# A change to a kernel

A Trainium2 kernel in raw Bass. Each change is traced through the code before it is run; then its result is given, and at the end why.

## The inputs

From the reference program:

~~~python
D_MODEL = 1024
BATCH = 1
SEQ = 1024
DEPTH = 1
RET_HEADS = 4
RET_DK = 128
RET_DV = 256
GLA_HEADS = 4
GLA_DK = 128
GLA_DV = 256
GLA_GATE_RANK = 16
GLA_GATE_NORMALIZER = 16.0
CHUNK = 128
N_BRANCHES = 2
N_EXPERTS = 16
EC_CAPACITY_FACTOR = 2
D_FF = 2816
ROPE_THETA = 10000.0
NORM_EPS = 1e-6
RET_QK = RET_HEADS * RET_DK
RET_V = RET_HEADS * RET_DV
GLA_QK = GLA_HEADS * GLA_DK
GLA_V = GLA_HEADS * GLA_DV
IN_SPLITS = (RET_QK, RET_QK, RET_V, RET_V,
             GLA_QK, GLA_QK, GLA_V, GLA_V, 2 * GLA_GATE_RANK,
             N_BRANCHES * D_MODEL)
D_IN = sum(IN_SPLITS)
kernel_name = 'hybrid_retention_gla_ec_moe_encoder'
_drawn_inputs = setup_inputs
def setup_inputs(seed: int = 0) -> dict:
    key = jax.random.key(seed)
    ks = jax.random.split(key, 24)
    L, D = DEPTH, D_MODEL
    f32 = jnp.float32
    def dense(k, shape, fan_in):
        return jax.random.normal(k, shape, f32) * fan_in ** -0.5
    def gain(k, shape):
        return 1.0 + 0.02 * jax.random.normal(k, shape, f32)
    gamma0 = 1.0 - 2.0 ** (-5.0 - np.arange(RET_HEADS))
    logit0 = jnp.asarray(np.log(gamma0) - np.log1p(-gamma0), f32)
    return {
        'x': jax.random.normal(ks[0], (BATCH, SEQ, D), f32),
        'positions': jnp.broadcast_to(jnp.arange(SEQ, dtype=jnp.int32), (BATCH, SEQ)),
        'norm_mix': gain(ks[1], (L, D)),
        'w_in': dense(ks[2], (L, D, D_IN), D),
        'ret_decay_fwd': logit0 + 0.05 * jax.random.normal(ks[3], (L, RET_HEADS), f32),
        'ret_decay_bwd': logit0 + 0.05 * jax.random.normal(ks[4], (L, RET_HEADS), f32),
        'ret_norm': gain(ks[5], (L, RET_V)),
        'gla_gate_w_fwd': dense(ks[6], (L, GLA_GATE_RANK, GLA_QK), GLA_GATE_RANK),
        'gla_gate_b_fwd': 0.1 * jax.random.normal(ks[7], (L, GLA_QK), f32),
        'gla_gate_w_bwd': dense(ks[8], (L, GLA_GATE_RANK, GLA_QK), GLA_GATE_RANK),
        'gla_gate_b_bwd': 0.1 * jax.random.normal(ks[9], (L, GLA_QK), f32),
        'gla_norm': gain(ks[10], (L, GLA_V)),
        'w_branch_ret': dense(ks[11], (L, RET_V, D), RET_V),
        'w_branch_gla': dense(ks[12], (L, GLA_V, D), GLA_V),
        'w_out': dense(ks[13], (L, D, D), D),
        'norm_ffn': gain(ks[14], (L, D)),
        'w_router': dense(ks[15], (L, D, N_EXPERTS), D),
        'w_gate': dense(ks[16], (L, N_EXPERTS, D, D_FF), D),
        'w_up': dense(ks[17], (L, N_EXPERTS, D, D_FF), D),
        'w_down': dense(ks[18], (L, N_EXPERTS, D_FF, D), D_FF),
        'norm_final': gain(ks[19], (D,)),
    }
def setup_inputs(seed=0):
    import zlib
    import numpy as np
    out = dict(_drawn_inputs(seed))
    spreads = {}
    factors = {'ret_norm': 5.868,
     'gla_gate_b_fwd': 4.179,
     'gla_gate_b_bwd': 4.279,
     'gla_norm': 6.069,
     'norm_ffn': 3.961,
     'norm_final': 2.833}
    for name, (base, spread) in spreads.items():
        noise = np.random.default_rng([zlib.crc32(name.encode()), seed]).standard_normal(out[name].shape)
        drawn = base * np.exp(spread * noise) if base else spread * noise
        out[name] = jnp.asarray(drawn.astype(out[name].dtype))
    for name, factor in factors.items():
        out[name] = (out[name] * factor).astype(out[name].dtype)
    return out
~~~

## The kernel

This version passes the check below. Parts that the changes do not touch are left out, as marked.

~~~python
import itertools
from contextlib import ExitStack
import numpy as np
import concourse.bass as bass
from concourse import mybir
ALU = mybir.AluOpType
ACT = mybir.ActivationFunctionType
F32 = mybir.dt.float32
F32R = mybir.dt.float32r
I32 = mybir.dt.int32
U32 = mybir.dt.uint32
AX_X = mybir.AxisListType.X
P = 128
SEQ = 1024
D = 1024
NT = SEQ // P
KC = D // P
HEADS = 4
# ... lines 19 to 21 left out
EXPERTS = 16
D_FF = 2816
CAPACITY = 2 * SEQ // EXPERTS
# ... lines 25 to 31 left out
C_IDENT, C_AHEAD, C_BEHIND, C_ROW = 0, 128, 256, 384
# ... lines 33 to 53 left out
class Chain:
    def __init__(self, eng, sem):
        self.eng, self.sem, self.base, self.n = eng, sem, 0, 0
    def start(self, base=0):
        self.base, self.n = base, 0
    def mark(self, ins):
        self.n += 1
        ins.then_inc(self.sem, 1)
    def wait(self):
        self.eng.wait_ge(self.sem, self.base + self.n)
    def link(self, ins):
        self.mark(ins)
        self.wait()
# ... lines 67 to 79 left out
def mixer(nc, sems, x_in, x, consts, norm_mix, w_in, decay, ret_norm, positions, gate_w, gate_b, gla_norm, w_branches,
          w_out, norm_ffn, w_router, cst, store, affinity, sums, x_mid, h_mid):
    HD, SLOTS, RAW = 2 * HEADS, 3, 2
    GROUPS = ((0, 1), (1, 2), (2, 4), (4, NT))
    MID_GROUPS = ((0, 2), (2, 4), (4, 6), (6, 7), (7, 8))
    HALF = SEQ // 2
# ... lines 86 to 89 left out
    def middle_of(hd):
# ... lines 91 to 98 left out
        if hd == HEADS - 1:
            low = [("L", 0, 0), ("L", 0, 1)]
# ... lines 101 to 146 left out
    nth_work = {u: n for n, u in enumerate(works)}
# ... lines 148 to 150 left out
    for n, s in enumerate(slot_of):
# ... lines 152 to 154 left out
    nth_lit = {u: n for n, u in enumerate(lit)}
    with ExitStack() as ctx:
        sb = lambda n, s, d=F32: ctx.enter_context(nc.sbuf_tensor(f"m_{n}", s, d))
        sem = lambda n: sems.enter_context(nc.semaphore(f"m_{n}"))
        psum = lambda n, s: ctx.enter_context(nc.psum_tensor(f"m_{n}", s, F32))
        hT = [sb(f"hT{k}", [P, KC, SEQ], F32R) for k in range(2)]
        hT_at = nc.sbuf_base - 8 * KC * SEQ
# ... lines 162 to 165 left out
        lit_sb = sb("lit", [P, 4, HALF])
        stage = sb("stage", [P, 4, HALF])
        stage_at = nc.sbuf_base - 4 * 4 * HALF
# ... lines 169 to 172 left out
        router = sb("router", [P, KC, EXPERTS])
# ... lines 174 to 182 left out
        logit = sb("logit", [P, NT, EXPERTS])
        peak = sb("peak", [P, 3, NT])
        proj = [psum(f"proj{b}", [P, HALF]) for b in range(2)]
        work = [psum(f"work{b}", [P, HALF]) for b in range(2)]
# ... lines 187 to 193 left out
        qk_raw = at("qk_raw", area_at, 0, [P, 2, SEQ])
        swapped_sb = at("swapped", area_at, 0, [P, 4, HALF])
        curve = at("curve", area_at, 2048, [P, 2, SEQ])
        tmp = at("tmp", area_at, 4096, [P, 2, SEQ])
        qd = at("qd", area_at, 6144, [P, 2, SEQ])
        kd = at("kd", area_at, 8192, [P, 2, SEQ])
        qw = at("qw", area_at, 10240, [P, 2, SEQ])
# ... lines 201 to 206 left out
        oT = [at(f"oT{k}", area_at, 16384 + 2048 * k, [P, 2, SEQ], F32R) for k in range(2)]
# ... lines 208 to 211 left out
        pos_i = at("pos_i", area_at, 10240, [P, SEQ], I32)
        merged = at("merged", area_at, 0, [P, KC, SEQ])
        mT = [at(f"mT{k}", area_at, 8192 * k, [P, KC, SEQ], F32R) for k in range(2)]
        gla_sum = at("gla_sum", area_at, 16384, [P, 4, HALF])
# ... lines 216 to 219 left out
        low_rank = store[0:33, :]
        gate_all = (cst[0:33, C_AHEAD:C_AHEAD + HEADS * DK], gate_back[:])
        ident = cst[:, C_IDENT:C_IDENT + P]
# ... lines 223 to 275 left out
        mid_rooted = sem("mid_rooted")
        h_normed = sem("h_normed")
        routed = sem("routed")
        x_stored = sem("x_stored")
        h_stored = [sem(f"h_stored{i}") for i in range(4)]
        stored = [(x_stored, 16 * NT)] + [(s, 16 * (NT // 4)) for s in h_stored]
# ... lines 282 to 287 stand in the diff
            return proj[nth_unit[u] % 2]
        def work_bank(u):
            return work[nth_work[u] % 2]
        def wait_proj(eng, u):
            eng.wait_ge(proj_done, nth_unit[u] + 1)
        def wait_work(eng, u):
            eng.wait_ge(work_done, nth_work[u] + 1)
# ... lines 295 to 298 left out
        def proj_took(ins, u):
            ins.then_inc(proj_taken[nth_unit[u] % 2], 1)
        def work_took(ins, u):
            ins.then_inc(work_taken[nth_work[u] % 2], 1)
        def wait_slot_free(eng, n):
            if freed_by[n] is None:
                if slot_of[n] == SLOTS:
                    for i in range(4):
                        eng.wait_ge(summed[i], 16 * 4 * HD)
                return
            kind, hd, i = blocks[freed_by[n]]
            if kind == "A":
                last = max(k for k, (w, _) in enumerate(qk_order(hd)) if w == i)
# ... lines 312 to 332 left out
        def _(sp):
            w = w_in[0].rearrange("(c p) n -> p c n", p=P)
            def load(n):
# ... lines 336 to 342 left out
                elif kind == "E":
                    src = w_branches[b][0][h * DV:(h + 1) * DV, i * HALF:(i + 1) * HALF
                                           ].rearrange("(c p) n -> p c n", p=P)
                elif kind == "O":
                    c = 1 if hd == 2 else 0
                    src = w_out[0][2 * P * i:2 * P * (i + 1), c * HALF:(c + 1) * HALF
# ... lines 349 to 360 left out
                with nc.allow_non_contiguous_dma(reason="128-byte rows of the gate's low rank"):
                    sp.dma_start(dst, src).then_inc(w_loaded[n % RAW], 16)
            sp.dma_start(cst[:, 0:P], consts[:, 0:P]).then_inc(gain_in, 16)
            with nc.allow_non_contiguous_dma(reason="a column of gains"):
# ... lines 365 to 370 left out
            sp.dma_start(pos_i[:], positions.to_broadcast([P, SEQ])).then_inc(table_in, 16)
            for k in range(2):
                sp.dma_start(lg[:, k, :], decay[k].to_broadcast([P, HEADS])).then_inc(table_in, 16)
            for b, gain in enumerate((ret_norm, gla_norm)):
                sp.dma_start(gains[b][:], gain).then_inc(small_in, 16)
            sp.dma_start(router[:], w_router[0].rearrange("(c p) n -> p c n", p=P)).then_inc(small_in, 16)
            with nc.allow_non_contiguous_dma(reason="a column of gains"):
# ... lines 378 to 386 left out
        def _(pool):
            def add_sum(hd, u):
# ... lines 389 to 391 left out
                dst = sums[hd // HEADS][j, :, half * HALF:(half + 1) * HALF]
                if hd % HEADS:
                    pool.wait_ge(summed[n % 4], 16 * ((n - 16) // 4 + 1))
                    pool.dma_start(dst, stage[:, n % 4], accum_op=ALU.add).then_inc(summed[n % 4], 16)
# ... lines 396 to 405 left out
            for hd in range(HD - 1):
# ... lines 407 to 409 left out
            for j in range(KC):
                if j == 0:
                    pool.wait_ge(keys_weighted, 2 * HEADS)
                if j == 4:
                    wait_work(pool, ("K", HD - 1, 3))
                if j == 6:
                    pool.wait_ge(out_done, NT * HD)
                pool.dma_start(merged[:, j, :], sums[0][j]).then_inc(r_in[j], 16)
            for u in range(16):
                add_sum(HD - 1, u)
            wait_sums(HD - 1)
            wait_proj(pool, ("E", HD - 1, 15))
# ... lines 422 to 433 left out
        def _(act):
            chain = Chain(act, act_chain)
            split = itertools.count()
            def split_high():
# ... lines 438 to 441 left out
                nc.scalar.activation(w_part[s][0][:, 0:width], w_raw[n % RAW][:, 0:width], ACT.Copy).then_inc(w_high, 1)
# ... lines 443 to 506 left out
            def high_of_flip(hd, i):
# ... lines 508 to 510 left out
                nc.scalar.activation(oT[0][:, i // 2, at], lit_sb[:, n % 4], ACT.Copy).then_inc(o_high, 1)
            def take_keys(hd):
                for i in range(2):
# ... lines 514 to 516 left out
                    for k in range(2):
                        ins = nc.scalar.activation(kw[:, 4 * i:4 * i + 4, k, :], src, ACT.Copy,
                                                   scale=cols[:, hd, k:k + 1])
                    work_took(ins, u)
            def read_gate(hd, i):
# ... lines 522 to 525 left out
                ins = nc.scalar.activation(tmp[:, i // 2, (i % 2) * HALF:(i % 2) * HALF + HALF], work_bank(u)[:], ACT.Abs)
# ... lines 527 to 530 left out
                else:
                    ins.then_inc(z_read, 1)
# ... lines 533 to 580 left out
            chain.link(nc.scalar.activation(lt[:, 0], lg[:], ACT.Abs))
            chain.link(nc.scalar.activation(lt[:, 0], lt[:, 0], ACT.Exp, scale=-1.0))
# ... lines 583 to 588 left out
            nc.scalar.activation(dec_ret[:], lt[:, 3], ACT.Exp, scale=float(P))
            for k in range(2):
                nc.scalar.activation(cols[:, :, k], lt[:, 3, k, :], ACT.Exp, scale=cst[:, C_COL + k:C_COL + k + 1])
            for h in range(HEADS):
                for k in range(2):
                    ins = nc.scalar.activation(rows[:, h, k, :], cst[:, C_ROW + k * P:C_ROW + (k + 1) * P], ACT.Exp,
                                               scale=lt[:, 3, k, h:h + 1])
            ins.then_inc(act_tables, 1)
            act.wait_ge(angles_done, 1)
            nc.scalar.activation(curve[:], curve[:], ACT.Sin).then_inc(act_tables, 1)
            for hd in range(HD):
# ... lines 600 to 630 left out
                for u in middle_of(hd):
# ... lines 632 to 635 left out
                    elif u[0] == "L":
                        at = slice(u[2] * HALF, (u[2] + 1) * HALF)
                        wait_proj(act, u)
                        proj_took(nc.scalar.activation(low_rank[0:2 * RANK, at], proj_bank(u)[0:2 * RANK, :], ACT.Copy), u)
                    elif u[0] == "Z":
# ... lines 641 to 643 left out
                if HEADS <= nxt < HD:
                    chain.wait()
                    chain.link(nc.scalar.activation(tmp[:], tmp[:], ACT.Exp, scale=-1.0))
# ... lines 647 to 658 left out
            for u in TAIL:
                if u[0] == "R":
                    light(u)
                else:
                    take_sum(HD - 1, u[2])
                if u == ("E", HD - 1, 0):
                    high_of_flip(HD - 1, 3)
                for _ in range(REFILL.get(u, 0)):
                    split_high()
            def high_of_merged(i):
                act.wait_ge(gated, i + 1)
                at = slice((i % 2) * HALF, (i % 2) * HALF + HALF)
                nc.scalar.activation(mT[0][:, i // 2, at], gla_sum[:, i % 4], ACT.Copy).then_inc(m_high, 1)
# ... lines 672 to 678 left out
            def square_mid(t, c):
# ... lines 680 to 682 left out
                nc.scalar.activation(lit_sb[:, 0], x_t[:, t, c * HALF:(c + 1) * HALF], ACT.Square,
                                     accum_out=stat[:, c, t:t + 1]).then_inc(mid_squared, 1)
            def copy_x(t, c):
# ... lines 686 to 689 left out
                work_took(nc.scalar.activation(xT_sb[:, t % 4, c * HALF:(c + 1) * HALF], work_bank(u)[:], ACT.Copy), u)
# ... lines 691 to 705 left out
                square_mid(t, 0)
            for t in range(NT):
                square_mid(t, 1)
                copy_x(t, 1)
                if t + 2 < NT:
                    copy_x(t + 2, 0)
# ... lines 712 to 723 stand in the diff
            split = itertools.count()
            def split_low():
                n = next(split)
                s, width = slot_of[n], block_width(n)
                dve.wait_ge(w_high, n + 1)
                nc.vector.tensor_tensor(w_part[s][1][:, 0:width], w_raw[n % RAW][:, 0:width],
                                        w_part[s][0][:, 0:width], ALU.subtract).then_inc(w_split, 1)
            def root_of_x(g):
                at = slice(*GROUPS[g])
                dve.wait_ge(x_squared, GROUPS[g][1])
                nc.vector.tensor_scalar(stat[:, 3, at], stat[:, 0, at], 1.0 / D, EPS, ALU.mult, ALU.add
# ... lines 735 to 740 left out
            def h_low_of(t):
                for half in range(2):
# ... lines 743 to 745 left out
                    work_took(nc.vector.tensor_tensor(hT[1][at], work_bank(u)[:].rearrange("p (c n) -> p c n", n=P),
                                                      hT[0][at], ALU.subtract), u)
            def rope_first(w):
# ... lines 749 to 753 left out
                chain.link(nc.vector.tensor_tensor(other, other, curve[:, 1, :], ALU.mult))
                nc.vector.tensor_tensor(dst, dst, other, ALU.add).then_inc(roped, 2)
            def rope(hd, i):
                u = ("A", hd, i)
                w, half = qk_order(hd)[i]
                at = slice(half * HALF, half * HALF + HALF)
# ... lines 760 to 763 left out
                chain.link(nc.vector.tensor_tensor(swapped_sb[:, i, :], swapped_sb[:, i, :], curve[:, 1, at], ALU.mult))
                wait_proj_taken(dve, u)
                nc.vector.tensor_tensor(dst, dst, swapped_sb[:, i, :], ALU.add).then_inc(roped, 1)
            def step_state(hd, i):
                u = ("S", hd, i)
                wait_work(dve, u)
                src, back = work_bank(u), NT - 2 - i
# ... lines 771 to 777 left out
                nc.vector.scalar_tensor_tensor(out=states[:, 0, i, :], in0=states[:, 0, i - 1, :], scalar=d_f,
                                               in1=src[:, 0:DV], op0=ALU.mult, op1=ALU.add)
                work_took(nc.vector.scalar_tensor_tensor(out=states[:, 1, back, :], in0=states[:, 1, back + 1, :],
                                                         scalar=d_b, in1=src[:, DV:2 * DV], op0=ALU.mult,
                                                         op1=ALU.add), u)
            def take_scores(hd, part):
                if is_ret(hd):
                    if part == 0:
                        for i in range(2):
                            u = ("Q", hd, i)
                            wait_work(dve, u)
                            work_took(nc.vector.tensor_tensor(probs_of(hd)[:, 4 * i:4 * i + 4, :],
                                                              work_bank(u)[:].rearrange("p (n i) -> p n i", i=P),
# ... lines 791 to 793 left out
                for i in (2 * part, 2 * part + 1):
                    u = ("Q", hd, i)
                    wait_work(dve, u)
                    src = work_bank(u)[:].rearrange("p (n w i) -> p n w i", n=2, w=2)
                    for k, c in enumerate((C_UPTO, C_AFTER)):
                        mask = cst[:, c:c + P].bitcast(U32).unsqueeze(1).to_broadcast([P, 2, P])
                        ins = nc.vector.copy_predicated(probs_of(hd)[:, 2 * i:2 * i + 2, :], mask, src[:, :, k, :])
                        if k == 0:
                            chain.link(ins)
                    work_took(ins, u)
# ... lines 804 to 807 left out
            def fold_gate(hd, i):
                u = ("Z", hd, i)
# ... lines 810 to 812 left out
                work_took(nc.vector.tensor_scalar(curve[:, i // 2, (i % 2) * HALF:(i % 2) * HALF + HALF], work_bank(u)[:],
                                                  0.0, 1.0 / GATE_NORMALIZER, ALU.min, ALU.mult), u)
            def log_gate(hd):
                dve.wait_ge(decay_logs, hd - HEADS + 1)
                chain.link(nc.vector.scalar_tensor_tensor(out=tmp[:], in0=tmp[:], scalar=-1.0 / GATE_NORMALIZER, in1=curve[:],
                                                          op0=ALU.mult, op1=ALU.add))
            def sum_gate(k):
                one = cst[:, C_ONE:C_ONE + 1].to_broadcast([P, P])
                for n in range(NT):
                    to, of = curve[:, k, n * P:(n + 1) * P], tmp[:, k, n * P:(n + 1) * P]
                    if k:
                        to, of = to[:, ::-1], of[:, ::-1]
                    ins = nc.vector.tensor_tensor_scan(to, one, of, 0.0, ALU.mult, ALU.add)
                chain.mark(ins)
# ... lines 827 to 842 left out
            def weigh_rows(hd):
# ... lines 844 to 846 left out
                for k in range(2):
                    ins = nc.vector.tensor_tensor(qw[:, k, :].rearrange("p (n i) -> p n i", i=P),
                                                  qd[:, 0, :].rearrange("p (n i) -> p n i", i=P),
                                                  rows[:, hd:hd + 1, k, :].to_broadcast([P, NT, P]), ALU.mult)
                ins.then_inc(q_weighted, 1)
            def head_stats(hd):
                for n in range(NT):
# ... lines 854 to 856 left out
                    chain.mark(nc.vector.bn_stats(bn[:, n, :], out[:, n, :]))
# ... lines 858 to 861 left out
                if is_ret(hd):
                    nc.vector.tensor_scalar(small[:, 0, :], mv[:, :, 1], EPS, None, ALU.add).then_inc(squares_done, 1)
# ... lines 864 to 868 left out
            def head_norm(hd):
                dve.wait_ge(rooted, hd + 1)
                inverse_root(nc, chain, small[:, 2, :], small[:, 1, :], small[:, 0, :], small[:, 3, :])
                for n in range(NT):
                    if is_ret(hd):
                        ins = nc.vector.tensor_scalar(o_n[:, n, :], out[:, n, :], mv[:, n, 0:1], small[:, 2, n:n + 1],
                                                      ALU.subtract, ALU.mult)
                    else:
                        ins = nc.vector.tensor_scalar(o_n[:, n, :], out[:, n, :], small[:, 2, n:n + 1], None, ALU.mult)
                    if n % 2:
                        ins.then_inc(out_normed, 1)
# ... lines 880 to 902 left out
            def gate_gla(i):
# ... lines 904 to 911 left out
                nc.vector.tensor_tensor(gla_sum[:, i % 4], gla_sum[:, i % 4], merged[at], ALU.add).then_inc(gated, 1)
# ... lines 913 to 939 left out
            def decay_rates():
# ... lines 941 to 943 left out
                for h in range(HEADS):
                    chain.link(nc.vector.tensor_scalar(dists[:, h, :], cst[:, C_AHEAD:C_AHEAD + P], lt[:, 3, 0, h:h + 1],
                                                       None, ALU.mult))
                    ins = nc.vector.scalar_tensor_tensor(out=dists[:, h, :], in0=cst[:, C_BEHIND:C_BEHIND + P],
                                                         scalar=lt[:, 3, 1, h:h + 1], in1=dists[:, h, :],
                                                         op0=ALU.mult, op1=ALU.add)
                ins.then_inc(tables_done, 1)
            nc.vector.memset(ones[:], 1.0).then_inc(ones_ready, 1)
            dve.wait_ge(gain_in, 32)
            for kc in range(KC):
                ins = nc.vector.tensor_scalar(diag[:, kc, :], ident, mix_gain[:, kc:kc + 1], None, ALU.mult)
            ins.then_inc(diag_done, 1)
# ... lines 956 to 980 left out
            split_low()
            take_turns(first, second)
            split_low()
# ... lines 984 to 992 left out
            for hd in range(HD):
                nxt = hd + 1
                if hd:
                    split_low()
# ... lines 997 to 1001 left out
                split_low()
# ... lines 1003 to 1005 left out
                if not is_ret(hd):
                    for i in range(4):
                        u = ("K", hd, i)
                        wait_work(dve, u)
                        work_took(nc.vector.tensor_copy(kw[:, 2 * i:2 * i + 2].rearrange("p n w d -> p (n w d)"),
                                                        work_bank(u)[:]), u)
                take_scores(hd, 0)
                split_low()
                take_scores(hd, 1)
                split_low()
                if hd:
                    split_low()
                else:
                    dve.wait_ge(small_in, 64)
                    nc.vector.tensor_tensor(router[:], router[:],
                                            ffn_gain[:].unsqueeze(2).to_broadcast([P, KC, EXPERTS]), ALU.mult
                                            ).then_inc(router_ready, 1)
                def after_fill(u):
# ... lines 1024 to 1027 left out
                    if u[0] in "AR" and u[2] % 2 or u == ("L", 0, 1):
                        split_low()
                held = None
                for u in middle_of(hd):
# ... lines 1032 to 1037 left out
                    if u[0] == "Z":
# ... lines 1039 to 1045 left out
                decays = HEADS <= nxt < HD
# ... lines 1047 to 1051 left out
                split_low()
# ... lines 1053 to 1063 left out
            split_low()
            for u in TAIL:
                if u[0] == "R":
                    gate_ret(u[2])
                for _ in range(REFILL.get(u, 0)):
                    split_low()
            for i in range(16):
# ... lines 1071 to 1073 left out
                if i % 2:
                    split_low()
            low_of_merged(15)
            def take_mid(q, i):
                t, c = (4 * q + i, 0) if q < 2 else (i, 1)
                at = (slice(None), t, slice(c * HALF, (c + 1) * HALF))
# ... lines 1080 to 1083 left out
                nc.vector.tensor_tensor(x_t[at], src, x_t[at], ALU.add).then_inc(mid_taken, 1)
            def root_of(g):
# ... lines 1086 to 1088 left out
                chain.link(nc.vector.tensor_tensor(stat[:, 3, at], stat[:, 0, at], stat[:, 1, at], ALU.add))
                nc.vector.tensor_scalar(stat[:, 3, at], stat[:, 3, at], 1.0 / D, EPS, ALU.mult, ALU.add
# ... lines 1091 to 1098 left out
            for _ in range(3):
                split_low()
            for i in range(4):
                take_mid(0, i)
            for _ in range(4):
                split_low()
            for i in range(4):
# ... lines 1106 to 1111 stand in the diff
                for g, (first, end) in enumerate(MID_GROUPS):
                    if end == t + 1:
                        root_of(g)
                        for t2 in range(first, end):
                            if t2 < NT - 1:
                                norm_mid(t2)
            wide = lambda a: a.unsqueeze(2).to_broadcast([P, NT, EXPERTS])
            dve.wait_ge(routed, NT)
            src = proj[0][:, 0:NT * EXPERTS].rearrange("p (t e) -> p t e", e=EXPERTS)
            chain.link(nc.vector.tensor_tensor(logit[:], src, wide(stat[:, 4, :]), ALU.mult))
            chain.link(nc.vector.tensor_reduce(peak[:, 0, :], logit[:], AX_X, ALU.max))
            nc.vector.tensor_tensor(logit[:], logit[:], wide(peak[:, 0, :]), ALU.subtract).then_inc(shifted, 1)
            dve.wait_ge(exped, 1)
            chain.link(nc.vector.tensor_reduce(peak[:, 1, :], logit[:], AX_X, ALU.add))
            chain.link(nc.vector.reciprocal(peak[:, 2, :], peak[:, 1, :]))
# ... lines 1127 to 1129 left out
        def _(pe):
# ... lines 1131 to 1143 left out
            def turn_x(t):
                pe.wait_ge(x_normed, t + 1)
                for half in range(2):
                    dst = begin_work(("N", 0, 2 * t + half))
                    for c in range(4):
                        kc = 4 * half + c
                        last = nc.tensor.transpose(dst[:, c * P:(c + 1) * P], x_sb[:, t, kc * P:(kc + 1) * P], ident)
                    last.then_inc(work_done, 1)
            def project(u, b, half, meanwhile=()):
                w, dst = part(b), begin_proj(u)
                if not meanwhile:
                    product(nc, dst[:], w, hT, lambda a, kc: a[:, kc * P:(kc + 1) * P],
                            lambda a, kc: a[:, kc, half * HALF:(half + 1) * HALF]).then_inc(proj_done, 1)
                    return
                for i, t in enumerate(meanwhile):
                    last = product(nc, dst[:], w, hT, lambda a, kc: a[:, (4 * i + kc) * P:(4 * i + kc + 1) * P],
                                   lambda a, kc: a[:, 4 * i + kc, half * HALF:(half + 1) * HALF], chunks=4,
# ... lines 1161 to 1177 left out
            def project_low(half):
                u = ("L", 0, half)
                w, dst = part(("L", 0, 0)), begin_proj(u)
                product(nc, dst[0:2 * RANK, :], w, hT, lambda a, kc: a[:, kc * 2 * RANK:(kc + 1) * 2 * RANK],
                        lambda a, kc: a[:, kc, half * HALF:(half + 1) * HALF]).then_inc(proj_done, 1)
            def project_v(hd, t):
# ... lines 1184 to 1186 left out
                for kb, w in enumerate((lower, upper)):
# ... lines 1188 to 1190 left out
            def branch(hd, i):
# ... lines 1192 to 1195 left out
                product(nc, dst[:], w, oT, lambda a, kc: a[:, kc * HALF + j * P:kc * HALF + (j + 1) * P],
                        lambda a, kc: a[:, kc, half * HALF:(half + 1) * HALF], chunks=2).then_inc(proj_done, 1)
            def turn_keys(hd, i):
                dst = begin_work(("K", hd, i))
                if is_ret(hd):
                    pe.wait_ge(roped, rope_count(hd, 1, i))
                    for n in range(4):
                        c = 4 * i + n
                        last = nc.tensor.transpose(dst[:, n * P:(n + 1) * P], kd[:, 0, c * P:(c + 1) * P], ident)
                else:
                    pe.wait_ge(keys_weighted, 2 * (hd - HEADS) + 2)
                    for n in range(2):
                        for k in range(2):
                            c = 2 * i + n
                            last = nc.tensor.transpose(dst[:, (2 * n + k) * DK:(2 * n + k + 1) * DK],
                                                       tmp[:, k, c * P:(c + 1) * P], ident)
# ... lines 1212 to 1253 left out
            def turn_gate(hd, i):
# ... lines 1255 to 1259 left out
                nc.tensor.matmul(begin_work(("Z", hd, i))[:], gate_all[k][:, h * DK:(h + 1) * DK],
                                 low_rank[:, half * HALF:(half + 1) * HALF], start=True, stop=True).then_inc(work_done, 1)
# ... lines 1262 to 1336 left out
            for u in TAIL:
                if u[0] == "R":
                    project_lit(u)
                else:
                    branch(HD - 1, u[2])
            for i in range(16):
                project_lit(("G", 0, i))
            def multiply(q, kb, i):
# ... lines 1345 to 1353 left out
                last = product(nc, dst, mT, w, lambda a, kc: a[:, 2 * kb + kc, t * P:(t + 1) * P],
                               lambda a, kc: a[:, kc * HALF:(kc + 1) * HALF], chunks=2, start=kb == 0, stop=kb == 3)
                if q < 2 or kb == 3:
                    last.then_inc(mid_done, 1)
            def turn_mid(t, c):
# ... lines 1359 to 1361 left out
                for n in range(4):
                    kc = 4 * c + n
                    last = nc.tensor.transpose(dst[:, n * P:(n + 1) * P], x_t[:, t, kc * P:(kc + 1) * P], ident)
                last.then_inc(work_done, 1)
            def route(t, c):
# ... lines 1367 to 1371 left out
                for kc in range(4 * c, 4 * c + 4):
                    last = nc.tensor.matmul(proj[0][:, t * EXPERTS:(t + 1) * EXPERTS],
# ... lines 1374 to 1397 left out
            for b in range(2):
                dst = begin_work(("T", 0, b))
                for c in range(4):
                    last = nc.tensor.transpose(dst[0:EXPERTS, c * P:(c + 1) * P], logit[:, 4 * b + c, :], ident)
                last.then_inc(work_done, 1)
    return stored
def experts(nc, sems, mid_stored, affinity, cst, x_mid, h_mid, w_gate, w_up, w_down):
# ... lines 1405 to 1408 left out
    RAW, PARTS, AHEAD = 9, 4, 3
# ... lines 1410 to 1425 left out
    for k, (kind, i, _, _) in enumerate(order):
# ... lines 1427 to 1430 left out
    ROUNDS = CAPACITY // 8
# ... lines 1432 to 1436 left out
    with ExitStack() as ctx:
        sb = lambda n, s, d=F32: ctx.enter_context(nc.sbuf_tensor(f"e_{n}", s, d))
        sem = lambda n: sems.enter_context(nc.semaphore(f"e_{n}"))
        psum = lambda n, s: ctx.enter_context(nc.psum_tensor(f"e_{n}", s, F32))
        raw = [sb(f"raw{s}", [P, SLOT]) for s in range(RAW)]
        part = [[sb(f"part{s}{k}", [P, SLOT], F32R) for k in range(2)] for s in range(PARTS)]
        xg = sb("xg", [P, D])
        xgT = [sb(f"xgT{k}", [P, KC, P], F32R) for k in range(2)]
        silu = sb("silu", [P, D])
# ... lines 1446 to 1455 stand in the diff
        token_now = sb("token_now", [P, 1], U32)
        token_next = sb("token_next", [P, 1], U32)
        idle = sb("idle", [P, 2])
        pool_idle = sb("pool_idle", [P, 2])
        gate_ps = psum("gate_ps", [P, 2, 512])
        up_ps = psum("up_ps", [P, 2, 512])
        y_ps = psum("y_ps", [P, 2, 512])
        turn = [psum(f"turn{b}", [P, 4, P]) for b in range(2)]
# ... lines 1464 to 1479 left out
        chosen = sem("chosen")
        lists_turned = sem("lists_turned")
        lists_taken = sem("lists_taken")
# ... lines 1483 to 1486 left out
        ident = cst[:, C_IDENT:C_IDENT + P]
        block = ctx.enter_context(nc.Block())
        def loop(eng, body):
            with eng.Fori(0, EXPERTS - 1) as e:
                body(e, False)
            body(EXPERTS - 1, True)
# ... lines 1493 to 1520 left out
        def _(pool):
            pool.sem_inc(y_free, 1)
            def carry_wait(at):
                nc.gpsimd.tensor_tensor(pool_idle[:, at:at + 1], cst[:, C_EPS:C_EPS + 1], cst[:, C_EPS:C_EPS + 1],
                                        ALU.add).then_inc(carried, 1)
# ... lines 1526 to 1532 left out
            def body(e, last):
# ... lines 1534 to 1542 left out
                pool.indirect_dma_start(x_mid, bass.IndirectOffsetOnAxis(ap=token_now[:, 0:1], axis=0), y_sb[:], None,
                                        compute_op=ALU.add).then_inc(scattered, 16)
# ... lines 1545 to 1548 left out
        def _(act):
            act.sem_inc(y_taken, 1)
            act.sem_inc(silu_done, 1)
            def split_high(e, k):
# ... lines 1553 to 1555 left out
                nc.scalar.activation(part[k % PARTS][0][:, 0:size(k)], raw[k % RAW][:, 0:size(k)], ACT.Copy
                                     ).then_inc(w_high, 1)
            def x_part(e, u):
                act.wait_ge(x_turned, 2 * e + u + 1)
                nc.scalar.activation(xgT[0][:, 4 * u:4 * u + 4, :], turn[u][:], ACT.Copy).then_inc(x_high, 1)
            for k in range(AHEAD):
# ... lines 1562 to 1564 left out
            def body(e, last):
                for p in range(UNITS):
                    for i in range(TILES):
                        if p == ends["gate", i] + 1:
                            act.wait_ge(unit_done, PARTS + UNITS * e + p)
                            act.wait_ge(act_done, TILES * e + i + 1)
                            nc.scalar.activation(columns(silu, i), bank(gate_ps, i), ACT.Silu).then_inc(silu_done, 1)
                        if p == ends["up", i] + 4:
                            for g in range(GROUPS):
                                n = group_blocks(i, g)
                                act.wait_ge(act_turned, GROUPS * (TILES * e + i) + g + 1)
                                nc.scalar.activation(actT[i % 2][0][:, 4 * g:4 * g + n, :], turn[g][:, 0:n, :],
                                                     ACT.Copy).then_inc(act_high, 1)
# ... lines 1578 to 1580 left out
                    k = p + AHEAD
# ... lines 1582 to 1588 left out
                nc.scalar.activation(y_sb[:].rearrange("p (h n) -> p h n", h=2), y_ps[:], ACT.Copy,
# ... lines 1590 to 1592 left out
        def _(dve):
            chain = Chain(dve, dve_chain)
            dve.sem_inc(act_done, 1)
            def split_low(e, k):
                dve.wait_ge(w_high, UNITS * e + k + 1)
                nc.vector.tensor_tensor(part[k % PARTS][1][:, 0:size(k)], raw[k % RAW][:, 0:size(k)],
                                        part[k % PARTS][0][:, 0:size(k)], ALU.subtract).then_inc(w_split, 1)
            def x_part(e, u):
# ... lines 1601 to 1608 stand in the diff
                chain.link(nc.vector.max(top[:, eight], now[:]))
                chain.mark(nc.vector.max_index(top_at[:, eight], top[:, eight], now[:]))
                if r < ROUNDS - 1:
# ... lines 1612 to 1624 stand in the diff
                for p in range(UNITS):
                    for i in range(TILES):
                        if p == ends["up", i] + 1:
                            dve.wait_ge(unit_done, PARTS + UNITS * e + p)
                            dve.wait_ge(silu_done, 1 + TILES * e + i + 1)
                            nc.vector.tensor_tensor(columns(act_sb, i), columns(silu, i), bank(up_ps, i), ALU.mult
                                                    ).then_inc(act_done, 1)
                        if p == ends["up", i] + 4:
                            for g in range(GROUPS):
                                n = group_blocks(i, g)
                                dve.wait_ge(act_high, GROUPS * (TILES * e + i) + g + 1)
                                nc.vector.tensor_tensor(actT[i % 2][1][:, 4 * g:4 * g + n, :], turn[g][:, 0:n, :],
# ... lines 1637 to 1641 left out
                    k = p + AHEAD
                    if k < UNITS:
                        split_low(e, k)
                    elif not last:
                        split_low(e + 1, k - UNITS)
                    if p == 6:
                        dve.wait_ge(y_free, e + 1)
                        if not last:
                            nc.vector.memset(idle[:, 0:1], 0.0)
                            nc.vector.tensor_copy(token_next[:], token[:, bass.ds(e + 1, 1)]).then_inc(indices_next, 1)
                            dve.wait_ge(indices_next, e + 2)
                        nc.vector.memset(idle[:, 1:2], 0.0)
                        nc.vector.tensor_copy(weight_now[:], weight[:, bass.ds(e, 1)])
                        nc.vector.tensor_copy(token_now[:], token[:, bass.ds(e, 1)]).then_inc(indices_now, 1)
            loop(dve, body)
        @block.tensor
# ... lines 1658 to 1666 stand in the diff
                    for c in range(4):
# ... lines 1668 to 1674 stand in the diff
                if i == 0:
                    pe.wait_ge(x_split, 2 * e + 2)
                else:
                    pe.wait_ge(act_split, GROUPS * (TILES * e + i))
                for g in range(GROUPS):
                    for c in range(group_blocks(i, g)):
                        b = 4 * g + c
                        last = nc.tensor.transpose(turn[g][:, c, :], act_sb[:, b * P:(b + 1) * P], ident)
                    last.then_inc(act_turned, 1)
            def body(e, last):
                for k, (kind, i, c0, n) in enumerate(order):
# ... lines 1686 to 1692 left out
                    if kind == "down":
# ... lines 1694 to 1697 left out
                        for j in range(n):
                            c = c0 + j
                            for xi, wi in ((0, 0), (0, 1), (1, 0)):
                                for half in range(2):
                                    ins = nc.tensor.matmul(
# ... lines 1703 to 1706 left out
                    else:
# ... lines 1708 to 1716 left out
                        for j in range(n):
                            kc = c0 + j
                            for xi, wi in ((0, 0), (0, 1), (1, 0)):
                                for half in range(2):
                                    ins = nc.tensor.matmul(
# ... lines 1722 to 1725 left out
                    ins.then_inc(unit_done, 1)
            loop(pe, body)
def normalize_output(nc, sems, x_in, x_mid, norm_final, cst, out):
    with ExitStack() as ctx:
        sb = lambda n, s, d=F32: ctx.enter_context(nc.sbuf_tensor(f"f_{n}", s, d))
        sem = lambda n: sems.enter_context(nc.semaphore(f"f_{n}"))
# ... lines 1732 to 1742 left out
        with nc.Block() as block:
# ... lines 1744 to 1762 left out
            def _(dve):
                chain = Chain(dve, dve_chain)
                dve.wait_ge(gain_in, 16)
                for t in range(NT):
                    dve.wait_ge(squared, t + 1)
                    nc.vector.tensor_scalar(stat[:, 3, t:t + 1], stat[:, 0, t:t + 1], 1.0 / D, EPS,
                                            ALU.mult, ALU.add).then_inc(meaned, 1)
# ... lines 1770 to 1774 left out
def build_encoder(nc, x, positions, consts, norm_mix, w_in, decay_fwd, decay_bwd, ret_norm, gate_w_fwd, gate_b_fwd,
                  gate_w_bwd, gate_b_bwd, gla_norm, w_branch_ret, w_branch_gla, w_out, norm_ffn, w_router,
                  w_gate, w_up, w_down, norm_final, out):
    dram = lambda n, s: nc.dram_tensor(n, s, F32, kind="Internal").ap()
    sums = (dram("ret_sum", (KC, P, SEQ)), dram("gla_sum", (KC, P, SEQ)))
    x_mid, h_mid = dram("x_mid", (SEQ, D)), dram("h_mid", (SEQ, D))
# ... lines 1781 to 1787 stand in the diff
        experts(nc, sems, stored, affinity, cst, x_mid, h_mid, w_gate, w_up, w_down)
        normalize_output(nc, sems, x_in, x_mid, norm_final, cst, out)
_INS = ["x", "positions", "consts", "norm_mix", "w_in", "ret_decay_fwd", "ret_decay_bwd", "ret_norm", "gla_gate_w_fwd",
        "gla_gate_b_fwd", "gla_gate_w_bwd", "gla_gate_b_bwd", "gla_norm", "w_branch_ret", "w_branch_gla", "w_out",
        "norm_ffn", "w_router", "w_gate", "w_up", "w_down", "norm_final"]
def kernel(**inputs):
# ... lines 1794 to 1804 left out
    out = nc.dram_tensor("out_dram", (1, SEQ, D), F32, kind="ExternalOutput").ap()
# ... lines 1806 to 1808 left out
~~~

## The check

Each version is built for the chip and then run in the instruction-level simulator with its race detector on. The run must end, and the outputs must be finite and agree with the reference within bounds. A version can fail by a data race, a semaphore race, a deadlock, NaN or inf, wrong values, a read of memory that it has not written, or a refusal by the build. The simulator fills memory that was never written with NaN and refuses most reads of bytes that still belong to an earlier tile. The race detector takes semaphore waits and drains, with what follows from them, as order. Queue order serves between TensorE's matmuls and transposes, except in the row-tile case below; on another engine it does not order a compute instruction's write after an earlier compute instruction's read, whatever the distance. It also counts as data races, when nothing orders them, two engines on one PSUM bank and 32-partition quadrant, reads included; two matmuls from different row tiles of one tiling mode into one bank and quadrant; and two Pool instructions in which different Q7 cores both read or both write the same 16 partitions, the cores being counted from each operand's start partition. A wait on an engine's compute instruction covers its earlier compute instructions. Most reads of SBUF or PSUM bytes last written under another tensor's name are refused, padding included.

## Change 1, to the kernel above

~~~diff
--- before.py
+++ after.py
@@ -282,6 +282,7 @@
         shifted = sem("shifted")
         exped = sem("exped")
         softmaxed = sem("softmaxed")
+        affinity_cleared = sem("affinity_cleared")
         dve_chain = sem("dve_chain")
         act_chain = sem("act_chain")
         def proj_bank(u):
@@ -712,12 +713,13 @@
                 for g, (_, end) in enumerate(MID_GROUPS):
                     if end == t + 1:
                         root_mid(g)
+            act.wait_ge(affinity_cleared, 1)
             act.wait_ge(shifted, 1)
             nc.scalar.activation(logit[:], logit[:], ACT.Exp).then_inc(exped, 1)
             for b in range(2):
                 u = ("T", 0, b)
                 wait_work(act, u)
-                nc.scalar.activation(affinity[:, HALF * b:HALF * (b + 1)], work_bank(u)[0:EXPERTS, :], ACT.Copy)
+                nc.scalar.activation(affinity[32 * b:32 * b + EXPERTS, :], work_bank(u)[0:EXPERTS, :], ACT.Copy)
         @block.vector
         def _(dve):
             chain = Chain(dve, dve_chain)
@@ -1106,6 +1108,8 @@
                 take_mid(1, i)
             for _ in range(2):
                 split_low()
+            wait_work(dve, ("Z", HD - 1, 3))
+            nc.vector.memset(affinity, 0.0).then_inc(affinity_cleared, 1)
             dve.wait_ge(row_in, 16)
             for t in range(NT):
                 take_mid(2, t)
@@ -1446,10 +1450,13 @@
         act_sb = sb("act", [P, D])
         actT = [[sb(f"actT{s}{k}", [P, KC, P], F32R) for k in range(2)] for s in range(2)]
         y_sb = sb("y", [P, D])
-        left = [silu[0:EXPERTS, :], act_sb[0:EXPERTS, :]]
-        top = sb("top", [EXPERTS, CAPACITY])
-        top_at = sb("top_at", [EXPERTS, CAPACITY], U32)
-        top_at_f = sb("top_at_f", [EXPERTS, CAPACITY])
+        ROWS, SECOND = 32 + EXPERTS, 32
+        left = [silu[0:ROWS, 0:SEQ // 2], act_sb[0:ROWS, 0:SEQ // 2]]
+        top = sb("top", [ROWS, CAPACITY])
+        top_at = sb("top_at", [ROWS, CAPACITY], U32)
+        pair = sb("pair", [ROWS, 2, CAPACITY])
+        first_wins = sb("first_wins", [P, EXPERTS], U32)
+        token_f = sb("token_f", [P, EXPERTS])
         weight = sb("weight", [P, EXPERTS])
         token = sb("token", [P, EXPERTS], U32)
         weight_now = sb("weight_now", [P, 1])
@@ -1601,8 +1608,6 @@
                 dve.wait_ge(x_high, 2 * e + u + 1)
                 nc.vector.tensor_tensor(xgT[1][:, 4 * u:4 * u + 4, :], turn[u][:], xgT[0][:, 4 * u:4 * u + 4, :],
                                         ALU.subtract).then_inc(x_split, 1)
-            for k in range(AHEAD):
-                split_low(0, k)
             now = affinity
             for r in range(ROUNDS):
                 eight = slice(8 * r, 8 * r + 8)
@@ -1612,13 +1617,22 @@
                     chain.link(nc.vector.match_replace(left[r % 2], top[:, eight], now[:], -1.0))
                     now = left[r % 2]
             chain.wait()
-            nc.vector.tensor_copy(top_at_f[:], top_at[:]).then_inc(chosen, 1)
+            for of, lists in enumerate((top, top_at)):
+                nc.vector.tensor_copy(pair[0:SECOND, of, :], lists[0:SECOND, :])
+                ins = nc.vector.tensor_copy(pair[SECOND:ROWS, of, :], lists[SECOND:ROWS, ::-1])
+            ins.then_inc(chosen, 1)
             dve.wait_ge(lists_turned, 1)
-            chain.link(nc.vector.tensor_copy(weight[:], turn[0][:, 0, 0:EXPERTS]))
-            ins = nc.vector.tensor_copy(token[:], turn[0][:, 1, 0:EXPERTS])
-            ins.then_inc(lists_taken, 1)
+            high, low = turn[0][:, 0, 0:EXPERTS], turn[0][:, 0, SECOND:ROWS]
+            chain.mark(nc.vector.tensor_scalar(token_f[:], turn[0][:, 1, SECOND:ROWS], float(SEQ // 2), None, ALU.add))
+            chain.link(nc.vector.tensor_copy(weight[:], low))
+            chain.link(nc.vector.tensor_tensor(first_wins[:], high, weight[:], ALU.is_ge))
+            chain.link(nc.vector.copy_predicated(token_f[:], first_wins[:], turn[0][:, 1, 0:EXPERTS]))
+            nc.vector.tensor_copy(token[:], token_f[:]).then_inc(lists_taken, 1)
             dve.wait_ge(lists_taken, 1)
             nc.vector.tensor_copy(token_next[:], token[:, 0:1]).then_inc(indices_next, 1)
+            nc.vector.tensor_tensor(weight[:], weight[:], high, ALU.max).then_inc(lists_taken, 1)
+            for k in range(AHEAD):
+                split_low(0, k)
             for u in range(2):
                 x_part(0, u)
             def body(e, last):
@@ -1658,9 +1672,9 @@
         def _(pe):
             pe.sem_inc(unit_done, PARTS)
             pe.wait_ge(chosen, 1)
-            nc.tensor.transpose(turn[0][:, 0, 0:EXPERTS], top[:], ident[0:EXPERTS, 0:EXPERTS])
-            nc.tensor.transpose(turn[0][:, 1, 0:EXPERTS], top_at_f[:], ident[0:EXPERTS, 0:EXPERTS]
-                                ).then_inc(lists_turned, 1)
+            for of in range(2):
+                last = nc.tensor.transpose(turn[0][:, of, 0:ROWS], pair[:, of, :], ident[0:ROWS, 0:ROWS])
+            last.then_inc(lists_turned, 1)
             def turn_x(e):
                 pe.wait_ge(gathered, 16 * e + 16)
                 for u in range(2):
@@ -1668,7 +1682,7 @@
                         kc = 4 * u + c
                         last = nc.tensor.transpose(turn[u][:, c, :], xg[:, kc * P:(kc + 1) * P], ident)
                     last.then_inc(x_turned, 1)
-            pe.wait_ge(lists_taken, 1)
+            pe.wait_ge(lists_taken, 2)
             turn_x(0)
             def turn_act(e, i):
                 pe.wait_ge(act_done, 1 + TILES * e + i + 1)
@@ -1781,7 +1795,7 @@
     with ExitStack() as sems, nc.sbuf_tensor("cst", [P, N_CONST], F32) as cst, \
             nc.sbuf_tensor("store", [P, SEQ], F32) as store:
         x_in = [sems.enter_context(nc.semaphore(f"x_in{t}")) for t in range(NT)]
-        affinity = store[0:EXPERTS, :]
+        affinity = store[0:32 + EXPERTS, 0:SEQ // 2]
         stored = mixer(nc, sems, x_in, x, consts, norm_mix, w_in, (decay_fwd, decay_bwd), ret_norm, positions,
                        (gate_w_fwd, gate_w_bwd), (gate_b_fwd, gate_b_bwd), gla_norm, (w_branch_ret, w_branch_gla),
                        w_out, norm_ffn, w_router, cst, store, affinity, sums, x_mid, h_mid)
~~~

### Trace

1. The diff, in order.
 - Mixer semaphores: one new name, `affinity_cleared`.
 - ACT tail: a wait on it; the copies of T banks 0 and 1 now go to `affinity` rows 0..15 and 32..47, 512 columns each.
 - DVE: `wait_work` on `("Z", 7, 3)`, then a memset of `affinity`, +1.
 - Experts' SBUF: `left`, `top`, `top_at` get 48 rows; `pair`, `first_wins`, `token_f` are new and `top_at_f` goes.
 - DVE prologue: three `split_low(0, k)` move from before the rounds to after the lists.
 - DVE merge: four copies into `pair`; then `token_f`, `weight`, `first_wins`, `token`, with `lists_taken` raised twice.
 - PE: two transposes of [48, 128] into `turn[0]`; `lists_taken` is awaited at 2.
 - `affinity` becomes `store[0:48, 0:512]`.

2. Memset against the old contents of `store`. `low_rank = store[0:33, :]` is written by ACT at L units and read by PE in `turn_gate`, whose matmul raises `work_done`. Can the memset overtake a read? Z units run to (7, 3), and `work_done` counts one PE queue in order, so `wait_ge(work_done, nth_work+1)` covers the last printed reader. The ACT writes of rows 0..31 came before those matmuls. Row 32's writer is left out, but the matmul needs its row. Other users of `store` in left-out lines cannot be judged. The name is the same throughout, so no foreign-tensor read arises. Closed by `wait_work(dve, ("Z", HD - 1, 3))`.

3. Memset against ACT's copies. The memset raises `affinity_cleared` to 1, and ACT has `act.wait_ge(affinity_cleared, 1)` before Exp and both copies. Could the two engines wait in a ring? DVE clears before `take_mid(2, t)`, and its only new wait is on a unit whose bank it already reads in `fold_gate`. ACT's wait comes after its whole middle work, just before `shifted`, which DVE raises later still. No ring.

4. The ACT copies. b = 0 reads `work_bank` rows 0..15 and writes rows 0..15, columns 0..511. b = 1 writes rows 32..47. Source and destination are both 16 x 512. The b = 1 output starts on quadrant 1 while its input starts on quadrant 0. Is that legal? The Trainium skill's SBUF page takes an operand's partitions from dim 0 of its own pattern, and both starts are multiples of 32; no printed rule ties output to input. The destination is SBUF. Bank b holds tokens 512b..512b+511 because its transposes take `logit[:, 4*b+c, :]`.

5. Crossing into the experts. DVE reads rows 0..47: 0..15 and 32..47 from ACT, 16..31 from the memset. The ACT copies carry no increment, as before; the only separation is the mixer's block end, whose opening line is left out. The access from the experts to this ACT output crosses the same boundary for both halves, and the new memset crosses it too, besides being ordered before ACT's copies. Nothing in the split alters this.

6. The rounds: `ROUNDS` = 16. r = 0: `max` over affinity [48, 512] into `top[:, 0:8]`, linked; `max_index` marked; `match_replace` into `left[0]` = silu[0:48, 0:512], linked. r = 7 reads `left[0]`, writes `left[1]`. r = 15 reads `left[0]` (written at r = 14) and replaces nothing. Are rows 16..31 harmful? They hold zeros; each round finds zeros and turns eight into -1, 120 of 512 in all, so values stay finite. Softmax values are not negative, so -1 never wins in live rows. Each half needs at most 128 of its 512, so 16 rounds suffice. `top` and `top_at` are fully written in all 48 rows.

7. Copies into `pair`. `chain.wait()` covers the last `max_index`. `pair[0:32, of]` takes rows 0..31 and `pair[32:48, of]` rows 32..47 reversed. Together they write all 48 x 2 x 128. Each has one input, starting in the output's quadrant. The reversed slice is the kind already used in `to[:, ::-1]`. The U32 to F32 conversion is exact for indices up to 511. `chosen` sits on the fourth copy; the check states that a wait on an engine's compute instruction covers its earlier compute instructions, so PE sees all four.

8. Transposes. Input [48, 128], identity [48, 48], output [128, 48] at `turn[0][:, 0]` and `[:, 1]`. Each fits in 128 columns of a 2 KiB bank. Both start at row 0, so they are not in different row tiles. Zeros and indices are finite. `lists_turned` rides on the second.

9. Is the merge correct? First list descending a0..a127; second reversed, so place i holds b(127-i). The maximum of a(i) and b(127-i) over all i is exactly the top 128 of the union. Place 0 compares a0 with b127; place 127 compares a127 with b0. If all winners lie in the first half, every a(i) ≥ b(127-i). Order within the list changes, but `weight` and `token` share place i, and gather and scatter both use the token.

10. Dependencies in the merge. `token_f` = second token + 512 is marked; the `weight` copy of `low` is linked, its wait covering both. `first_wins` reads `high` (PSUM) and `weight` (SBUF): one PSUM tensor input, inside the PSUM page's limit. It gives 1 or 0 in U32, fit for a mask. `copy_predicated` overwrites `token_f` where `high` wins and is linked, then `token` is copied from it. On a tie the first half supplies the token and both weights are equal. Tokens remain distinct, which the accumulating scatter needs. The `token` copy raises `lists_taken` to 1; DVE waits for 1 before `token_next` reads it.

11. Final `weight` maximum. It reads `weight` and `high`, and writes `weight` in place; the earlier reader `first_wins` is linked. Could PE overwrite `turn[0]` meanwhile? PE waits for 2, reached only after this instruction. Can value 1 be met by the wrong increment? The second increment is issued after DVE's wait on 1. No semaphore race.

12. When is `weight` read next? At p == 6, `weight_now` copies `weight[:, ds(0, 1)]` with no direct wait on the maximum. Stale? Before it, `x_part(0, 0)` waits `x_high` ≥ 1; ACT raised that after `x_turned` ≥ 1, which PE raised after `lists_taken` ≥ 2. The order holds transitively.

13. Moved `split_low`. The old position waited for `w_high` 1, 2, 3; the new one does so before `x_part`. ACT's AHEAD loop precedes its body and needs parts 0..2 of 4. Loading has 9 raw slots, so three unsplit ones do not stall the first loads. PE waits for tokens first, not for `w_split`. `token_next` is now published before the splits, so the gather can proceed. Body p = 0 begins with k = 3 on ACT and DVE, so counts stay aligned. The printed lines show no cycle; ACT's lines 1562 to 1564 are left out.

14. Reuse of `silu` and `act_sb`. ACT's Silu waits for `unit_done`, downstream of PE's wait on `chosen`, hence of every round. DVE's write of `act_sb` follows the same handshakes. No overlap.

15. Space: `pair` 1024 B, `first_wins` and `token_f` 64 B each, less 512 B: +640 B per partition. `SLOT` is left out, so no total forms. The semaphore count is not fully printed either; it grows by one.

16. Weighing. No fault found in ordering, coverage, arithmetic or operand legality. The riskiest new access is the late in-place `weight` maximum, which reads `turn[0]` while PE is about to refill it; `pe.wait_ge(lists_taken, 2)` closes it. The remaining risk lies in unseen users of `store` and the unformed space total. The forecast is a pass.

Verdict before the run: it passes the check (chance of passing: 86 in 100).

### Result

The version passed the check. It also gave the right result on a Trainium2 chip.

## Why change 1 passed

A near version failed with a data race:

~~~text
RaceCondition: Single-core race (core 0)
READ(e_weight) without proper synchronization with prior op WRITE(e_weight) which is DVE instruction #1020, but this READ is only synchronized with DVE instructions through #1018.
Prior Instruction I-11936 : DVE TensorCopy out=[dt.float32@e_weight_set:[[16, 128], [1, 16]]] in=[dt.float32@e_turn0_set+32:[[512, 128], [1, 16]]] 
Current Instruction I-11937 : DVE TensorTensor out=[dt.uint32@e_first_wins_set:[[16, 128], [1, 16]]] in=[dt.float32@e_turn0_set:[[512, 128], [1, 16]], dt.float32@e_weight_set:[[16, 128], [1, 16]]] op=AluOpType.is_ge  update:S[e_dve_chain]++1
~~~

From that version to this one:

~~~diff
--- before.py
+++ after.py
@@ -1625,5 +1625,5 @@
             high, low = turn[0][:, 0, 0:EXPERTS], turn[0][:, 0, SECOND:ROWS]
             chain.mark(nc.vector.tensor_scalar(token_f[:], turn[0][:, 1, SECOND:ROWS], float(SEQ // 2), None, ALU.add))
-            nc.vector.tensor_copy(weight[:], low)
+            chain.link(nc.vector.tensor_copy(weight[:], low))
             chain.link(nc.vector.tensor_tensor(first_wins[:], high, weight[:], ALU.is_ge))
             chain.link(nc.vector.copy_predicated(token_f[:], first_wins[:], turn[0][:, 1, 0:EXPERTS]))
~~~

The most fragile place is the new read of `weight` straight after its write on the same engine. `chain.link(nc.vector.tensor_copy(weight[:], low))` raises `e_dve_chain` and waits for the count, so `first_wins` reads the finished list. That wait also covers the marked `token_f` write.

In the near version the copy was bare. Its message names I-11936, the TensorCopy into `e_weight` from `e_turn0` at offset 32, as DVE instruction #1020. The reader is I-11937, the `is_ge` into `e_first_wins`, synchronized only through #1018. Only the link on that copy differs.

The deciding rule is that, off TensorE, queue order does not order a compute instruction's read after an earlier compute instruction's write on the same engine. The check's message shows it, and the Trainium skill's Vector engine page says the per-op DRAIN does not make such a read safe. The page measured other instruction pairs, and this one on a chip was not run.

Later uses are also held. `first_wins`, itself linked, precedes the in-place maximum, and `pe.wait_ge(lists_taken, 2)` keeps PE off `turn[0]` until that maximum ends. The `weight_now` copy follows through `x_turned` and `x_high`.

The trace in hindsight. The forecast was right. Step 10 decided it: "the `weight` copy of `low` is linked", and that wait orders the copy before `first_wins`, the pair that the near version's message names. Step 16 ranked the later maximum as riskiest, though steps 10 and 11 close both. The recounts hold: 15 replacements of 8 give 120, and the listed tensors add 640 bytes. Steps 2, 5, 13 and 15 rested partly on left-out lines. The result settles those doubts about other users of `store`, the block boundary, ACT's omitted lines and the space total for the checker, and the right result on the chip agrees.

To carry over. When a change adds a chain of small Vector instructions, check that every read of a tensor written just before on that engine is preceded by a wait that covers that write (on it, on a later compute instruction of that engine, or on another engine's signal raised after that engine had waited for it), or by an explicit drain, not merely by a wait on an earlier marked one.
